# A change to a kernel

A Trainium2 kernel in Tile for eight cores. Each change is traced through the code before it is run; then its result is given, and at the end why.

## The inputs

From the reference program:

~~~python
D_MODEL = 1024
BATCH = 1
SEQ = 1024
DEPTH = 1
GRID_W = 64
CTX_LEN = 256
EPS = 1e-6
F_GROUPS = 4
F_GROUP_DIM = 128
F_WIDTH = F_GROUPS * F_GROUP_DIM
DN_HEADS = 4
DN_DK = 128
DN_DV = 128
DN_WIDTH = DN_HEADS * DN_DV
DN_CONV = 3
DN_CHUNK = 64
MLA_HEADS = 8
MLA_Q_LORA = 384
MLA_KV_LORA = 256
MLA_NOPE = 64
MLA_ROPE = 32
MLA_V = 64
MLA_WIDTH = MLA_HEADS * MLA_V
ROPE_BASE = 10000.0
Q_BLOCK = 128
N_BRANCH = 3
BRANCH_WIDTH = 512
IN_WIDTHS = (F_WIDTH, F_WIDTH,
             DN_HEADS * DN_DK, DN_HEADS * DN_DK, DN_WIDTH, DN_WIDTH, 4 * DN_HEADS,
             MLA_Q_LORA, MLA_KV_LORA, MLA_ROPE, MLA_WIDTH,
             N_BRANCH * D_MODEL)
D_IN = 2 * F_WIDTH + 2 * DN_HEADS * DN_DK + 2 * DN_WIDTH + 4 * DN_HEADS + MLA_Q_LORA + MLA_KV_LORA + MLA_ROPE + MLA_WIDTH + N_BRANCH * D_MODEL
kernel_name = 'hybrid_fourier_deltanet_mla_diffusion_trunk'
_drawn_inputs = setup_float32
def setup_float32(seed: int = 0) -> dict:
    key = jax.random.key(0)
    ks = jax.random.split(key, 24)
    f32 = jnp.float32
    def nrm(k, shape, fan_in):
        return jax.random.normal(k, shape, f32) * (fan_in ** -0.5)
    def gain(k, shape):
        return 1.0 + 0.02 * jax.random.normal(k, shape, f32)
    dt = jnp.exp(jax.random.uniform(ks[10], (DEPTH, 2, DN_HEADS), f32, math.log(1e-3), math.log(1e-1)))
    dn_dt_bias = dt + jnp.log(-jnp.expm1(-dt))
    dn_a_log = jnp.log(jax.random.uniform(ks[11], (DEPTH, 2, DN_HEADS), f32, 1.0, 16.0))
    return {
        'x': jax.random.normal(ks[0], (BATCH, SEQ, D_MODEL), f32),
        'c': jax.random.normal(ks[1], (BATCH, D_MODEL), f32),
        'ctx': jax.random.normal(ks[2], (BATCH, CTX_LEN, D_MODEL), f32),
        'c_ctx': jax.random.normal(ks[3], (D_MODEL,), f32),
        'w_mod': nrm(ks[4], (DEPTH, D_MODEL, 3 * D_MODEL), D_MODEL),
        'b_mod': 0.02 * jax.random.normal(ks[5], (DEPTH, 3 * D_MODEL), f32),
        'g_pre': gain(ks[6], (DEPTH, D_MODEL)),
        'g_post': gain(ks[7], (DEPTH, D_MODEL)),
        'w_in': nrm(ks[8], (DEPTH, D_MODEL, D_IN), D_MODEL),
        'f_w': nrm(ks[9], (DEPTH, F_GROUPS, F_GROUP_DIM, F_GROUP_DIM), F_GROUP_DIM),
        'dn_conv': nrm(ks[12], (DEPTH, DN_CONV, 2 * DN_HEADS * DN_DK + DN_WIDTH), DN_CONV),
        'dn_a_log': dn_a_log,
        'dn_dt_bias': dn_dt_bias,
        'dn_norm': gain(ks[13], (DEPTH, DN_DV)),
        'mla_q_norm': gain(ks[14], (DEPTH, MLA_Q_LORA)),
        'mla_w_uq': nrm(ks[15], (DEPTH, MLA_Q_LORA, MLA_HEADS * (MLA_NOPE + MLA_ROPE)), MLA_Q_LORA),
        'mla_kv_norm': gain(ks[16], (DEPTH, MLA_KV_LORA)),
        'mla_w_ukv': nrm(ks[17], (DEPTH, MLA_KV_LORA, MLA_HEADS * (MLA_NOPE + MLA_V)), MLA_KV_LORA),
        'w_branch': nrm(ks[18], (DEPTH, N_BRANCH, BRANCH_WIDTH, D_MODEL), BRANCH_WIDTH),
        'w_out': nrm(ks[19], (DEPTH, D_MODEL, D_MODEL), D_MODEL),
    }
def setup_float32(seed=0):
    import zlib
    import numpy as np
    out = dict(_drawn_inputs(seed))
    spreads = {}
    factors = {'g_pre': 3.803, 'g_post': 5.822, 'dn_norm': 7.34, 'mla_q_norm': 8.0, 'mla_kv_norm': 8.0}
    for name, (base, spread) in spreads.items():
        noise = np.random.default_rng([zlib.crc32(name.encode()), seed]).standard_normal(out[name].shape)
        drawn = base * np.exp(spread * noise) if base else spread * noise
        out[name] = jnp.asarray(drawn.astype(out[name].dtype))
    for name, factor in factors.items():
        out[name] = (out[name] * factor).astype(out[name].dtype)
    return out
def setup_inputs():
    return {k: jnp.asarray(v).astype(jnp.bfloat16) for k, v in setup_float32(0).items()}
~~~

## The kernel

This version passes the check below. Parts that the changes do not touch are left out, as marked.

~~~python
import numpy as np
import ml_dtypes
import concourse.bass as bass
from concourse import mybir
from concourse.libnrt import PhysicalAddress, TRN2_NUM_CORES_PER_NODE
from concourse.replica_groups import get_dma_mask_from_physical, logical_to_physical_core_id
BF = mybir.dt.bfloat16
F32 = mybir.dt.float32
HF = mybir.dt.float16
ACT = mybir.ActivationFunctionType
ALU = mybir.AluOpType
AX = mybir.AxisListType
MESH = ("core_a", "core_b", "hbm")
GROUPS = [list(range(8))]
O_FAX, O_FAZ, O_Q, O_DZ, O_AB, O_CQ, O_MZ, O_GATE = 0, 512, 1024, 2560, 3072, 3088, 3760, 4272
LEVELS = (1, 2, 4, 8, 16, 32, 64)
def input_shard_spec():
    return {"w_mod": (None, None, MESH), "b_mod": (None, MESH)}
def _tables():
    bf = ml_dtypes.bfloat16
    i = np.arange(128)
    eye = np.eye(128, dtype=np.float32)
# ... lines 23 to 43 left out
    row, col = np.repeat(np.arange(16), 64), np.tile(np.arange(64), 16)
# ... lines 45 to 47 left out
    kt = np.zeros((8, 128, 70), np.float32)
# ... lines 49 to 54 left out
        kt[r, r, 68] = 1.0
# ... lines 56 to 58 left out
DBG = None
def kernel(tc, ins, outs):
    nc = tc.nc
    dbg = DBG or (lambda *a: None)
# ... lines 63 to 75 left out
    with es:
        sb = es.enter_context(tc.sbuf_pool(name="sb", bufs=1))
        wk = es.enter_context(tc.sbuf_pool(name="wk", bufs=2))
        psp = es.enter_context(tc.psum_pool(name="psp", bufs=1))
        def ps(tag, dt=F32):
            return psp.tile([128, 512 if dt == F32 else 1024], dt, name="ps_" + tag, tag=tag, bufs=NB[tag])
        NST = 2
        NB = {"g": 4, "m": 2, "f": 2}
        V, S, G, T, SY = nc.vector, nc.scalar, nc.gpsimd, nc.tensor, nc.sync
        def mm(o, l, r, st, sp):
            return T.matmul(o, l, r, start=st, stop=sp)
        bmd = sb.tile([128, 3], BF, name="bmd")
        cc = sb.tile([128, 2, 8], BF, name="cc")
        SY.dma_start(out=cc[:, 0, :], in_=ins["c"][0].rearrange("(p k) -> p k", p=128))
        SY.dma_start(out=cc[:, 1, :], in_=ins["c_ctx"][:].rearrange("(p k) -> p k", p=128))
        wmod = sb.tile([128, 8, 384], BF, name="wmod", tag="wmsg")
        SY.dma_start(out=wmod[:], in_=ins["w_mod"][0].rearrange("(p k) n -> p k n", p=128))
        SY.dma_start(out=bmd[:], in_=ins["b_mod"][0].rearrange("(a p) -> p a", p=128))
        xo = sb.tile([128, 1024], BF, name="xo")
        SY.dma_start(out=xo[:], in_=x[0, bass.ds(pid * 128, 128), :])
        cb = sb.tile([128, 12 * 128], BF, name="cb")
        SY.dma_start(out=cb[:], in_=d_cbf[bass.ds(dr, 1), :, :].squeeze(0))
        vec = sb.tile([61, 128], BF, name="vec")
# ... lines 99 to 105 left out
        co = sb.tile([36, 1024], BF, name="co")
        spid = S.partition_id()
        for i, (src, a, m, n) in enumerate(((x, 1023, 128, 1024), (x, 128, 128, 1024), (ctx, 255, 32, 256), (ctx, 32, 32, 256))):
            q = (0, 1, 2, 35)[i]
            S.dma_start(out=co[q:q + 1, :], in_=src[0, bass.ds((spid * m + a) % n, 1), :])
        S.dma_start(out=co[3:35, :], in_=ctx[0, bass.ds(spid * 32, 32), :])
        kt = sb.tile([128, 70], F32, name="kt")
        SY.dma_start(out=kt[:], in_=d_kt[bass.ds(pid, 1), :, :].squeeze(0))
        ident = cb[:, 0:128]
        maskY = [cb[:, (1 + l) * 128:(2 + l) * 128] for l in range(7)]
        negN, negT = cb[:, 8 * 128:9 * 128], cb[:, 9 * 128:10 * 128]
        cd, sd = cb[:, 10 * 128:11 * 128], cb[:, 11 * 128:12 * 128]
        ones = sb.tile([128, 128], BF, name="ones")
        V.memset(ones[:], 1.0)
        ones128 = sb.tile([128, 128], BF, name="ones128")
        V.memset(ones128[:], 128.0)
        mhalf = sb.tile([128, 8], F32, name="mhalf")
        V.memset(mhalf[:], -0.5)
        def rsq(o, i, eps):
            V.tensor_scalar(out=o, in0=i, scalar1=eps, scalar2=None, op0=ALU.add)
            G.tensor_tensor(out=o, in0=o, in1=mhalf[:, 0:o.shape[-1]], op=ALU.pow)
        sc_c = sb.tile([128, 8, 2], BF, name="sc_c")
# ... lines 128 to 132 left out
        mod_me = sb.tile([128, 3, 2], F32, name="mod_me")
        V.tensor_tensor(out=mod_me[:], in0=pm[:, 0:6].rearrange("p (a b) -> p a b", b=2),
                        in1=bmd[:].unsqueeze(2).to_broadcast([128, 3, 2]), op=ALU.add)
        ss = sb.tile([128, 2], F32, name="ss")
        V.memset(ss[:, 1:2], 1.0)
        junk = sb.tile([128, 2, 1024], BF, name="junk", tag="plyo")
        S.activation(junk[:, 0, :], xo[:], ACT.Square, accum_out=ss[:, 0:1], scale=1.0 / 32)
        V.tensor_tensor_reduce(out=junk[0:36, 1, :], in0=co[:], in1=co[:], scale=1.0 / 1024, scalar=0.0,
                               op0=ALU.mult, op1=ALU.add, accum_out=ss[0:36, 1:2])
        rr = sb.tile([128, 2], F32, name="rr")
        mod = sb.tile([128, 8, 6], F32, name="mod")
# ... lines 144 to 148 left out
        dgo = sb.tile([128, 2, 128], HF, name="dgo")
# ... lines 150 to 153 left out
        vt = sb.tile([128, 61], F32, name="vt")
        V.tensor_copy(out=vt[:], in_=pv[:, 0:61])
        w_mla = sb.tile([128, 8, 688], BF, name="w_mla", tag="wmo")
        wqkv = sb.tile([128, 8, 1536], BF, name="wqkv", tag="wqpp")
# ... lines 158 to 165 left out
        cf = sb.tile([128, 384], F32, name="cf")
        SY.dma_start(out=cf[:], in_=d_cf[bass.ds(dr, 1), :, :].squeeze(0))
        alg = sb.tile([128, 1], BF, name="alg")
        dtb = sb.tile([128, 1], BF, name="dtb")
        SY.dma_start(out=alg[:], in_=ins["dn_a_log"][0].flatten()[bass.ds(pid, 1)].partition_broadcast(128))
        SY.dma_start(out=dtb[:], in_=ins["dn_dt_bias"][0].flatten()[bass.ds(pid, 1)].partition_broadcast(128))
        triA, triS, onesF = cf[:, 0:128], cf[:, 128:256], cf[:, 256:384]
        wuq = sb.tile([128, 3, 96], BF, name="wuq")
        SY.dma_start(out=wuq[:], in_=ins["mla_w_uq"][0][:, bass.ds(pid * 96, 96)].rearrange("(k p) c -> p k c", p=128))
        wukv = sb.tile([128, 2, 128], BF, name="wukv")
# ... lines 176 to 178 left out
        am = sb.tile([128, 8, 2], F32, name="am")
        V.scalar_tensor_tensor(out=am[:], in0=modv[:, 8:16, :], scalar=1.0,
                               in1=vt[:, 0:8].unsqueeze(2).to_broadcast([128, 8, 2]), op0=ALU.add, op1=ALU.mult)
        bm = modv[:, 0:8, :]
        ggp = sb.tile([128, 8], F32, name="ggp")
        V.tensor_tensor(out=ggp[:], in0=modv[:, 16:24, 0], in1=vt[:, 8:16], op=ALU.mult)
        hTo = sb.tile([128, 8, 164], HF, name="hTo")
        def affine(i, o, src, k, t):
            if i % 2 == 0:
                S.activation(o, src, ACT.Identity, bias=bm[:, k, t:t + 1], scale=am[:, k, t:t + 1])
            else:
                V.tensor_scalar(out=o, in0=src, scalar1=am[:, k, t:t + 1], scalar2=bm[:, k, t:t + 1], op0=ALU.mult, op1=ALU.add)
# ... lines 191 to 214 left out
        sm = sb.tile([128, 3], F32, name="sm")
        V.memset(sm[:], 1.0)
        junk_m = sb.tile([128, 384], BF, name="junk_m")
# ... lines 218 to 221 left out
        lat = sb.tile([128, 6, 128], HF, name="lat")
        lac = sb.tile([32, 3, 128], HF, name="lac")
# ... lines 224 to 226 left out
        V.tensor_scalar(out=lat[:, 3:5, :].rearrange("p a b -> p (a b)"), in0=pk[:, 0:256], scalar1=sm[:, 1:2], scalar2=None, op0=ALU.mult)
        V.tensor_scalar(out=lac[:, 0:2, :].rearrange("p a b -> p (a b)"), in0=pc[0:32, 0:256], scalar1=sm[0:32, 2:3], scalar2=None, op0=ALU.mult)
        V.tensor_copy(out=lac[:, 2, 64:96], in_=pc[0:32, 256:288])
        V.tensor_copy(out=lac[:, 2, 0:16], in_=pc[0:32, 288:304])
        V.tensor_copy(out=lat[:, 5, 0:16], in_=pq[:, 0:16])
        kpe = sb.tile([128, 3, 32], F32, name="kpe")
        V.tensor_copy(out=kpe[:, 0, :], in_=pk[:, 256:288])
# ... lines 234 to 237 left out
        V.tensor_tensor(out=kpe[:, 1, :], in0=kpe[:, 0, :], in1=kt[:, 0:32], op=ALU.mult)
        V.tensor_tensor(out=lat[:, 5, 64:96], in0=kpe[:, 1, :], in1=kpe[:, 2, :], op=ALU.add)
        identh = sb.tile([128, 128], HF, name="identh")
        V.tensor_copy(out=identh[:], in_=ident)
# ... lines 242 to 246 left out
        lat_me = sb.tile([128, 864], HF, name="lat_me")
        V.tensor_copy(out=lat_me[:], in_=ptr[:, 0:864])
        identd = sb.tile([128, 128], BF, name="identd")
        V.tensor_copy(out=identd[:, 0:1], in_=hTo[:, 7, 163:164])
        V.tensor_copy(out=identd[:], in_=ident)
        dcv = sb.tile([128, 36, 128], BF, name="dcv", tag="dckr")
# ... lines 253 to 257 left out
        pre = sb.tile([128, 12, 164], BF, name="pre", tag="plyo")
# ... lines 259 to 268 left out
        qkv_me = sb.tile([128, 8, 486], BF, name="qkv_me", tag="gw")
# ... lines 270 to 276 left out
        wst0 = [sb.tile([128, 8, 512], BF, name="wst", tag="wst", bufs=NST) for _ in range(2)]
        V.tensor_copy(out=wst0[0][:, 0, 0:1], in_=lat_me[:, 0:1])
        V.tensor_copy(out=wst0[1][:, 0, 0:1], in_=qkv_me[:, 7, 0:1])
        w_fax = sb.tile([128, 8, 512], BF, name="w_fax", tag="fax")
        V.tensor_copy(out=w_fax[:, 0, 0:1], in_=qkv_me[:, 7, 0:1])
        qtab = sb.tile([96, 2048], HF, name="qtab")
        SY.dma_start(out=qtab[64:96, :], in_=d_qt[:, :])
        fw = sb.tile([128, 4, 128], BF, name="fw")
        dft = sb.tile([128, 8, 256], BF, name="dft")
        wst = list(wst0) + [None] * 7
        w_cols = (O_FAZ, O_DZ, O_MZ) + tuple(O_GATE + j * 512 for j in range(6))
        def load_gate(j):
            if wst[j] is None:
                wst[j] = sb.tile([128, 8, 512], BF, name="wst", tag="wst", bufs=NST)
            SY.dma_start(out=wst[j][:], in_=w_in[0, :, w_cols[j]:w_cols[j] + 512].rearrange("(k p) c -> p k c", p=128))
            if j == 1:
                SY.dma_start(out=w_fax[:], in_=w_in[0, :, 0:512].rearrange("(k p) c -> p k c", p=128))
            if j == 3:
                SY.dma_start(out=fw[:], in_=ins["f_w"][0].rearrange("g c d -> c g d"))
                SY.dma_start(out=dft[:].rearrange("p t c -> p (t c)"), in_=d_dft[bass.ds(pid, 1), :, :].squeeze(0))
        load_gate(0)
        load_gate(1)
        lat_all = sb.tile([128, 8, 864], HF, name="lat_all", tag="late")
        qkv_all = sb.tile([128, 8, 486], BF, name="qkv_all", tag="qall")
        with tc.collective(replica_groups=GROUPS, shared_outs=[lat_all[:], qkv_all[:]], sems=2) as c_:
            i0 = c_.remote_dma_broadcast_einops(lat_all[:], lat_me[:], remote_sem=c_.sems[0], repeat="R p f -> S p R f")
            i1 = c_.remote_dma_broadcast_einops(qkv_all[:], qkv_me[:], remote_sem=c_.sems[1], rearrange="R p S c -> S p R c")
            c_.wait_inc(c_.sems[0], i0, acquire=[lat_all[:]])
            c_.wait_inc(c_.sems[1], i1, acquire=[qkv_all[:]])
        dbg("lat_all", lat_all[:])
        def gather(o, i, pat, kind="repeat"):
            with tc.collective(replica_groups=GROUPS, shared_outs=[o], sems=1) as c:
                (r,) = c.sems
                inc_ = c.remote_dma_broadcast_einops(o, i, remote_sem=r, **{kind: pat})
                c.wait_inc(r, inc_, acquire=[o])
        CH = ((0, 1), (2, 3, 4, 5), (6, 7, 8, 9))
        vdr = V.partition_id() // 4
# ... lines 314 to 316 left out
        zs = sb.tile([128, 12, 128], BF, name="zs")
        sg = sb.tile([128, 24, 128], BF, name="sg", tag="wmsg")
        fill_q = []
        def gate_unit(st, j, c):
# ... lines 321 to 328 left out
            if j < 3:
                tz = sb.tile([128, 4, 128], BF, name="tz", bufs=2)
# ... lines 331 to 337 left out
        def fax_unit(st, h):
            if h == 0:
                st["p"] = ps("f")
            for k in range(4 * h, 4 * h + 4):
                mm(st["p"][:], hTo[:, k, 1:129], w_fax[:, k, :], k == 0, k == 7)
            if h == 0:
                return
            fax_me = sb.tile([128, 512], BF, name="fax_me", tag="faxme")
            S.copy(fax_me[:], st["p"][:])
            shared["fax"] = fax_all = sb.tile([128, 8, 512], BF, name="fax_all", tag="fax")
            gather(fax_all[:], fax_me[:], "R p f -> S p R f")
        def queue_gate(j):
            st = {}
            for c in range(4):
                fill_q.append(lambda c=c: gate_unit(st, j, c))
        def queue_fax():
            st = {}
            for h in range(2):
                fill_q.append(lambda h=h: fax_unit(st, h))
        def fill(n):
            for _ in range(n):
                if fill_q:
                    fill_q.pop(0)()
# ... lines 361 to 365 left out
        wuqb, wukvb = wuq, wukv
        wuq = sb.tile([128, 3, 96], HF, name="wuqh")
        wukv = sb.tile([128, 2, 128], HF, name="wukvh")
# ... lines 369 to 372 left out
        wrot = sb.tile([128, 3, 2, 2, 8], HF, name="wrot")
# ... lines 374 to 377 left out
        qT = sb.tile([97, 1024], HF, name="qT")
        kT = sb.tile([97, 1280], HF, name="kT")
        vx = sb.tile([128, 10, 65], BF, name="vx")
        G.memset(kT[96:97, :], 64.0)
        V.memset(vx[:, :, 64:65], 1.0)
        for hf in range(2):
# ... lines 384 to 396 left out
            rt = wk.tile([96, 512], HF, name="rt", bufs=1)
# ... lines 398 to 402 left out
        S.copy(kT[0:64, 1024:1280], p[0:64, 0:256])
        G.tensor_copy(out=kT[64:96, 0:1024].rearrange("p (r c) -> p r c", r=8), in_=lat_all[64:96, :, 640:768])
        G.tensor_copy(out=kT[64:96, 1024:1280].rearrange("p (r c) -> p r c", r=8), in_=lat_all[64:96, :, 832:864])
        ctl = sb.tile([128, 2, 256], HF, name="ctl", tag="faxme")
        for k in range(2):
            G.tensor_copy(out=ctl[:, k, :].rearrange("p (r c) -> p r c", r=8), in_=lat_all[:, :, 768 + k * 32:800 + k * 32])
        abc = sb.tile([16, 256], HF, name="abc")
        V.tensor_copy(out=abc[:].rearrange("p (r c) -> p r c", r=8), in_=lat_all[0:16, :, 832:864])
        sel = sb.tile([16, 2], HF, name="sel")
        V.tensor_copy(out=sel[:], in_=kt[0:16, 68:70])
        p = ps("g")
        for n in range(10):
            lh = abc[:, n * 128:(n + 1) * 128] if n < 2 else lat_all[0:16, n - 2, 640:768]
            mm(p[:, 2 * n:2 * n + 2], lh, sel[:], True, True)
        gb = sb.tile([128, 10, 2], F32, name="gb")
        gbn = p[:, 0:20].rearrange("p (n c) -> p n c", c=2)
        for n in range(10):
            i = n + vdr * (1 - 2 * n) if n < 2 else n + vdr * (11 - 2 * n)
            V.tensor_copy(out=gb[:, n:n + 1, :], in_=gbn[:, bass.ds(i, 1), :])
        gg = sb.tile([128, 6, 10], F32, name="gg")
        z, g_, beta = gg[:, 0, :], gg[:, 1, :], gg[:, 2, :]
        V.tensor_scalar(out=z, in0=gb[:, :, 0], scalar1=dtb[:], scalar2=None, op0=ALU.add)
        V.scalar_tensor_tensor(out=gg[:, 3, :], in0=z, scalar=-1.0, in1=z, op0=ALU.mult, op1=ALU.max)
        S.activation(gg[:, 3, :], gg[:, 3, :], ACT.Exp, scale=-1.0)
        S.activation(gg[:, 3, :], gg[:, 3, :], ACT.Ln, bias=1.0)
        V.scalar_tensor_tensor(out=g_, in0=z, scalar=0.0, in1=gg[:, 3, :], op0=ALU.max, op1=ALU.add)
        ea = sb.tile([128, 1], F32, name="ea")
        S.activation(ea[:], alg[:], ACT.Exp)
        V.tensor_scalar(out=g_, in0=g_, scalar1=ea[:], scalar2=-1.0, op0=ALU.mult, op1=ALU.mult)
        S.activation(beta, gb[:, :, 1], ACT.Tanh, scale=0.5)
        V.tensor_scalar(out=beta, in0=beta, scalar1=0.5, scalar2=0.5, op0=ALU.mult, op1=ALU.add)
        dbg("gg", gg[:, 0:4, :])
        def values(b0, bn):
            p = ps("g")
            for b in range(bn):
                for k in range(2):
                    lh = lat_all[:, b, 384 + k * 128:512 + k * 128] if b0 == 0 else ctl[:, k, b * 128:(b + 1) * 128]
                    mm(p[:, b * 64:(b + 1) * 64], lh, wukv[:, k, 64:128], k == 0, k == 1)
            S.copy(vx[:, b0:b0 + bn, 0:64], p[:, 0:bn * 64].rearrange("p (b c) -> p b c", c=64))
        values(0, 8)
        values(8, 2)
        nmx = sb.tile([128, 8, 3], F32, name="nmx")
        nm1 = sb.tile([128, 8], BF, name="nm1")
        def row_max(t):
            for e, (a, b) in enumerate(((0, 512), (512, 1024), (1024, 1280))):
                p = ps("m")
                mm(p[:, 0:b - a], qT[0:96, t * 128:(t + 1) * 128], kT[0:96, a:b], True, True)
                V.reduce_max(out=nmx[:, t, e:e + 1], in_=p[:, 0:b - a], axis=AX.X)
        qkv = sb.tile([128, 3, 1280], BF, name="qkv")
        qa4 = qkv_all[:].rearrange("p r (s c) -> p r s c", s=3)
        for n in range(10):
            dst = qkv[:, :, n * 128:(n + 1) * 128]
            if n < 2:
                V.tensor_copy(out=dst.rearrange("p s (r c) -> p r s c", r=4), in_=qa4[:, bass.ds(4 * n + vdr * (4 - 8 * n), 4), :, 130:162])
# ... lines 457 to 460 left out
        rqk = sb.tile([128, 2, 10], F32, name="rqk")
        cf3 = sb.tile([128, 3, 10], F32, name="cf3")
        eg = sb.tile([128, 4, 10], F32, name="eg")
        S32 = sb.tile([128, 128], F32, name="S32")
        V.memset(S32[:], 0.0)
        Sbf = [sb.tile([128, 128], BF, name=f"Sbf{n}") for n in range(11)]
        V.memset(Sbf[0][:], 0.0)
        o_sl = sb.tile([128, 8, 128], BF, name="o_sl")
        nat = sb.tile([128, 3, 10, 128], BF, name="nat", tag="qall")
        Nm, at, Tb = nat[:, 0], nat[:, 1], nat[:, 2]
        Tt = sb.tile([128, 10, 128], BF, name="Tt")
        Yb = sb.tile([128, 10, 128], BF, name="Yb")
        kr = sb.tile([128, 10, 4, 128], BF, name="kr", tag="dckr")
        gw = sb.tile([128, 10, 3, 128], BF, name="gw", tag="gw")
        nWU, nMT = gw[:, :, 0:2, :], gw[:, :, 2, :]
        qe = sb.tile([128, 10, 128], BF, name="qe")
        gA = sb.tile([128, 10, 128], F32, name="gA")
        ex = {}
        def tri_sums():
            p = ps("g")
            mm(p[:, 0:10], triA, g_, True, True)
            mm(p[:, 10:20], triS, g_, True, True)
            mm(p[:, 20:30], onesF, g_, True, True)
            S.activation(eg[:, 0:3, :].rearrange("p a b -> p (a b)"), p[:, 0:30], ACT.Exp)
            for n in range(10):
                S.mul(gA[:, n, :], triA, g_[:, n:n + 1])
        def norms(gi):
            chs = CH[gi]
            w, c0, lo, hi = len(chs) * 128, chs[0] * 128, chs[0], chs[-1] + 1
            p = ps("g")
            sq = sb.tile([128, 2, 512], BF, name="sq", bufs=2)
            S.activation(sq[:, :, 0:w], qkv[:, 0:2, c0:c0 + w], ACT.Square)
            for s in range(2):
                for e, n in enumerate(chs):
                    mm(p[:, s * 10 + n:s * 10 + n + 1], sq[:, s, e * 128:(e + 1) * 128], (ones128, ones)[s][:, 0:1], True, True)
            for s, ep in ((1, 1e-6), (0, 128e-6)):
                V.tensor_scalar(out=rqk[:, s, lo:hi], in0=p[:, s * 10 + lo:s * 10 + hi], scalar1=ep, scalar2=None, op0=ALU.add)
                G.tensor_tensor(out=rqk[:, s, lo:hi], in0=rqk[:, s, lo:hi], in1=mhalf[:, 0:hi - lo], op=ALU.pow)
            V.tensor_tensor(out=cf3[:, 2, lo:hi], in0=rqk[:, 1, lo:hi], in1=beta[:, lo:hi], op=ALU.mult)
            V.tensor_tensor(out=cf3[:, 0, lo:hi], in0=cf3[:, 2, lo:hi], in1=rqk[:, 1, lo:hi], op=ALU.mult)
            V.tensor_tensor(out=cf3[:, 1, lo:hi], in0=cf3[:, 0, lo:hi], in1=eg[:, 0, lo:hi], op=ALU.mult)
        def decays(gi):
            chs = CH[gi]
            nn, w = len(chs), len(chs) * 128
            ex[gi] = sb.tile([128, 2, 4, 128], BF, name="ex", bufs=2)
            for s in range(2):
                p = ps("g")
                for e, n in enumerate(chs):
                    sl = slice(e * 128, (e + 1) * 128)
                    if s == 0:
                        mm(p[:, sl], gA[:, n, :], triS, True, False)
                    else:
                        mm(p[:, sl], triS, gA[:, n, :], True, False)
                    mm(p[:, sl], ident, (negN, negT)[s], False, True)
                S.activation(ex[gi][:, s, 0:nn, :], p[:, 0:w].rearrange("p (n c) -> p n c", c=128), ACT.Exp)
        def products(gi):
            chs = CH[gi]
            nn, w, lo, hi = len(chs), len(chs) * 128, chs[0], chs[-1] + 1
            pN, pT = ps("g"), ps("g")
            for e, n in enumerate(chs):
                sl = slice(e * 128, (e + 1) * 128)
                kc, qc = qkv[:, 1, n * 128:(n + 1) * 128], qkv[:, 0, n * 128:(n + 1) * 128]
                mm(pN[:, sl], kc, kc, True, True)
                mm(pT[:, sl], kc, qc, True, True)
            for e, n in enumerate(chs):
                V.scalar_tensor_tensor(out=Nm[:, n, :], in0=pN[:, e * 128:(e + 1) * 128], scalar=cf3[:, 0, n:n + 1],
                                       in1=ex[gi][:, 0, e, :], op0=ALU.mult, op1=ALU.mult)
            V.tensor_tensor(out=Nm[:, lo:hi, :], in0=Nm[:, lo:hi, :], in1=ident.unsqueeze(1).to_broadcast([128, nn, 128]), op=ALU.add)
            V.tensor_tensor(out=at[:, lo:hi, :], in0=pT[:, 0:w].rearrange("p (n c) -> p n c", c=128), in1=ex[gi][:, 1, 0:nn, :], op=ALU.mult)
        fill(4)
        row_max(0)
        tri_sums()
        fill(2)
        row_max(1)
        norms(0)
        norms(1)
        norms(2)
        decays(0)
        fill(2)
        row_max(2)
        decays(1)
        products(0)
        row_max(3)
        fill(1)
        decays(2)
        products(1)
        row_max(4)
        fill(1)
        products(2)
        row_max(5)
        fill(2)
        row_max(6)
        row_max(7)
        V.tensor_reduce(out=nm1[:], in_=nmx[:], axis=AX.X, op=ALU.max, negate=True)
        pPt = sb.tile([128, 10, 1024], BF, name="pPt", tag="wqpp")
        pP = [pPt[:, n, :] for n in range(10)]
        m_sl = sb.tile([128, 8, 64], BF, name="m_sl")
        rz = sb.tile([128, 8], F32, name="rz")
        m_all = sb.tile([128, 8, 64], BF, name="m_all")
        def max_rows():
            for hf in range(2):
                p = ps("m")
                for t in range(4):
                    mm(p[96:97, t * 128:(t + 1) * 128], nm1[:, hf * 4 + t:hf * 4 + t + 1], ident, True, True)
                S.mul(qT[96:97, hf * 512:(hf + 1) * 512], p[96:97, :], 1.0 / 64)
        def probs(kb, hf):
            p = ps("m")
            mm(p[:], kT[:, kb * 128:(kb + 1) * 128], qT[:, hf * 512:(hf + 1) * 512], True, True)
            S.activation(pP[kb][:, hf * 512:(hf + 1) * 512], p[:], ACT.Exp)
        def attend(hf):
            p = ps("m")
            for t in range(4):
                q0 = (hf * 4 + t) * 128
                for kb in range(10):
                    mm(p[:, t * 65:t * 65 + 65], pP[kb][:, q0:q0 + 128], vx[:, kb, :], kb == 0, kb == 9)
            pv3 = p[:, 0:260].rearrange("p (t c) -> p t c", c=65)
            V.reciprocal(rz[:, hf * 4:hf * 4 + 4], pv3[:, :, 64])
            V.tensor_tensor(out=m_sl[:, hf * 4:hf * 4 + 4, :], in0=pv3[:, :, 0:64],
                            in1=rz[:, hf * 4:hf * 4 + 4].unsqueeze(2).to_broadcast([128, 4, 64]), op=ALU.mult)
            if hf:
                gather(m_all[:], m_sl[:], "R p S c -> S p R c", kind="rearrange")
# ... lines 582 to 584 left out
        def att(n):
            for _ in range(n):
                if att_q:
                    att_q.pop(0)()
        w_out = sb.tile([128, 8, 1024], BF, name="w_out", tag="wmo")
        cT, cB = None, None
        for l in range(7):
            Y = Yb if l else Tt
            for gi, chs in enumerate(CH):
                nn = len(chs)
                w, lo, hi = nn * 128, chs[0], chs[-1] + 1
# ... lines 596 to 602 left out
            for gi, chs in enumerate(CH):
# ... lines 604 to 609 left out
                if l:
                    p = ps("g")
                    for e, n in enumerate(chs):
                        mm(p[:, e * 128:(e + 1) * 128], cB[:, n, :], Y[:, n, :], True, True)
                    S.copy(Tt[:, lo:hi, :], p[:, 0:w].rearrange("p (n c) -> p n c", c=128))
                if l < 6:
                    V.tensor_copy(out=Tb[:, lo:hi, :], in_=pB[:, 0:w].rearrange("p (n c) -> p n c", c=128))
            cT, cB = Tt, Tb
            if l in (1, 2, 3, 4, 5):
                for n in (2 * l - 2, 2 * l - 1):
                    p = ps("g", BF)
                    for s in range(3):
                        T.transpose(p[:, s * 128:(s + 1) * 128], qkv[:, s, n * 128:(n + 1) * 128], ident)
                    S.activation(kr[:, n, 0, :], p[:, 128:256], ACT.Copy, scale=cf3[:, 1, n:n + 1])
                    V.tensor_scalar(out=kr[:, n, 1, :], in0=p[:, 256:384], scalar1=cf3[:, 2, n:n + 1], scalar2=None, op0=ALU.mult)
                    V.tensor_scalar(out=kr[:, n, 2, :], in0=p[:, 128:256], scalar1=eg[:, 1, n:n + 1], scalar2=None, op0=ALU.mult)
                    V.tensor_scalar(out=kr[:, n, 3, :], in0=p[:, 0:128], scalar1=eg[:, 0, n:n + 1], scalar2=-1.0, op0=ALU.mult, op1=ALU.mult)
            att(2)
            fill(1)
            if l == 3:
                V.tensor_copy(out=w_out[:, 0, 0:1], in_=Yb[:, 9, 0:1])
                SY.dma_start(out=w_out[:], in_=ins["w_out"][0].rearrange("(k p) c -> p k c", p=128))
        att(99)
        wball = sb.tile([128, 3, 4, 1024], BF, name="wball", tag="wqpp")
        wbr = [wball[:, b] for b in range(3)]
        def load_branch(b, after):
            V.tensor_copy(out=wbr[b][:, 0, 0:1], in_=after)
            SY.dma_start(out=wbr[b], in_=ins["w_branch"][0, b].rearrange("(k p) c -> p k c", p=128))
        late = sb.tile([128, 8, 864], BF, name="late", tag="late")
        lf = late[:].rearrange("p a b -> p (a b)")
        yT = sb.tile([128, 12, 128], BF, name="yT")
        cfw = sb.tile([128, 2, 4, 128], BF, name="cfw")
        pq_ = lf[:, 5632:6656].rearrange("p (a b) -> p a b", b=256)
        def filter_weights(j):
            p = ps("f")
            mm(p[:], (cd, sd)[j], fw[:].rearrange("p g d -> p (g d)"), True, True)
            S.copy(cfw[:, j, :, :], p[:].rearrange("p (g d) -> p g d", d=128))
        def row_dft(st, gI):
            e = gI % 2
            if e == 0:
                st["p"] = ps("f")
            for t in range(8):
                mm(st["p"][:, e * 256:(e + 1) * 256], shared["fax"][:, t, gI * 128:(gI + 1) * 128], dft[:, t, :], t == 0, t == 7)
            if e:
                V.tensor_copy(out=pq_[:, gI - 1:gI + 1, :], in_=st["p"][:].rearrange("p (e c) -> p e c", c=256))
        def filtered():
            p = ps("f")
            for gI in range(4):
                for j in range(2):
                    mm(p[:, gI * 128:(gI + 1) * 128], cfw[:, j, gI, :], pq_[:, gI, j * 128:(j + 1) * 128], j == 0, j == 1)
            V.tensor_tensor(out=yT[:, 0:4, :], in0=p[:].rearrange("p (g c) -> p g c", c=128), in1=zs[:, 0:4, :], op=ALU.mult)
# ... lines 661 to 663 left out
        def prep(a):
            p = ps("g")
            for e in range(2):
                mm(p[:, e * 256:e * 256 + 256], cT[:, a + e, :], kr[:, a + e, 0:2, :].rearrange("p a c -> p (a c)"), True, True)
            S.copy(nWU[:, a:a + 2, :, :], p[:].rearrange("p (n s c) -> p n s c", n=2, s=2))
# ... lines 669 to 711 left out
        o_all = sb.tile([128, 8, 128], BF, name="o_all")
        dbg("S", Sbf[2][:])
        gather(o_all[:], o_sl[:], "R p S c -> S p R c", kind="rearrange")
        fill(99)
        gbc = lf[:, 0:1024]
        dgg = lf[:, 1024:2048].rearrange("p (a b) -> p a b", b=128)
        ggl = sb.tile([128, 8], F32, name="ggl")
        V.tensor_copy(out=ggl[:, 0:1], in_=S32[:, 0:1])
        V.tensor_copy(out=ggl[:], in_=ggp[:])
# ... lines 721 to 726 left out
        V.tensor_tensor(out=yT[:, 8:12, :], in0=p[:, 0:512].rearrange("p (a b) -> p a b", b=128), in1=zs[:, 8:12, :], op=ALU.mult)
        br = sb.tile([128, 3, 8, 128], BF, name="br", tag="wgbr")
        mg = lf[:, 2048:3072].rearrange("p (a b) -> p a b", b=128)
        def branch(b):
            for h2 in range(2):
                p = ps("f" if b == 0 else "m")
                hs = slice(h2 * 4, h2 * 4 + 4)
                for c in range(4):
                    for k in range(4):
                        a = (h2 * 4 + c) * 128
                        mm(p[:, c * 128:(c + 1) * 128], wbr[b][:, k, a:a + 128], yT[:, b * 4 + k, :], k == 0, k == 3)
                V.scalar_tensor_tensor(out=br[:, b, hs, :], in0=sg[:, b * 8 + h2 * 4:b * 8 + h2 * 4 + 4, :], scalar=1.0,
                                       in1=p[:].rearrange("p (a b) -> p a b", b=128), op0=ALU.add, op1=ALU.mult)
                if b == 2:
                    V.tensor_tensor(out=br[:, 0, hs, :], in0=br[:, 0, hs, :], in1=br[:, 2, hs, :], op=ALU.add)
                elif b == 1:
                    V.tensor_tensor(out=mg[:, hs, :], in0=br[:, 0, hs, :], in1=br[:, 1, hs, :], op=ALU.add)
        branch(0)
        branch(2)
        for hf in range(2):
            p = ps("f")
            mm(p[:], ones[:], dgg[:, hf * 4:hf * 4 + 4, :].rearrange("p a b -> p (a b)"), True, True)
            S.copy(gbc[:, hf * 512:(hf + 1) * 512], p[:])
        os_ = lf[:, 4096:4608].rearrange("p (a b) -> p a b", b=128)
        V.tensor_tensor(out=os_, in0=o_all[:, 0:4, :], in1=o_all[:, 4:8, :], op=ALU.add)
        so = sb.tile([128, 4], F32, name="so")
        for j in range(4):
            if j % 2:
                S.activation(junk_m[:, 0:128], os_[:, j, :], ACT.Square, accum_out=so[:, j:j + 1], scale=128.0 ** -0.5)
            else:
                V.tensor_tensor_reduce(out=junk_m[:, 128:256], in0=os_[:, j, :], in1=os_[:, j, :], scale=1.0 / 128, scalar=0.0,
                                       op0=ALU.mult, op1=ALU.add, accum_out=so[:, j:j + 1])
        rsq(so[:], so[:], 1e-6)
        dso = lf[:, 4608:5120].rearrange("p (a b) -> p a b", b=128)
        V.tensor_tensor(out=dso, in0=ident.unsqueeze(1).to_broadcast([128, 4, 128]), in1=so[:].unsqueeze(2).to_broadcast([128, 4, 128]), op=ALU.mult)
        p = ps("g")
        for j in range(4):
            mm(p[:, j * 128:(j + 1) * 128], os_[:, j, :], dso[:, j, :], True, True)
        V.scalar_tensor_tensor(out=yT[:, 4:8, :], in0=p[:].rearrange("p (a b) -> p a b", b=128), scalar=vt[:, 19:20],
                               in1=zs[:, 4:8, :], op0=ALU.mult, op1=ALU.mult)
        dbg("yT", yT[:])
        branch(1)
        sy = sb.tile([128, 2], F32, name="sy")
        py = [ps("m"), ps("m")]
        for hf in range(2):
            for k in range(8):
                mm(py[hf][:], mg[:, k, :], w_out[:, k, hf * 512:(hf + 1) * 512], k == 0, k == 7)
            S.activation(lf[:, 5120:5632], py[hf][:], ACT.Square, accum_out=sy[:, hf:hf + 1], scale=1.0 / 32)
        ry = sb.tile([128, 1], F32, name="ry")
        V.tensor_tensor(out=ry[:], in0=sy[:, 0:1], in1=sy[:, 1:2], op=ALU.add)
        rsq(ry[:], ry[:], 16e-6)
        yo = sb.tile([128, 1024], F32, name="yo", tag="plyo")
        fin = [lf[:, 3072 + hf * 512:3584 + hf * 512] for hf in range(2)]
        fall = [sb.tile([128, 8, 512], BF, name="fall", tag="wst", bufs=NST) for _ in range(2)]
        for t in fall:
            G.memset(t[:], 0.0)
        for hf in range(2):
            cs = slice(hf * 512, (hf + 1) * 512)
            V.scalar_tensor_tensor(out=yo[:, cs], in0=py[hf][:], scalar=ry[:], in1=gbc[:, cs], op0=ALU.mult, op1=ALU.mult)
            V.tensor_tensor(out=fin[hf], in0=yo[:, cs], in1=xo[:, cs], op=ALU.add)
        with tc.collective(replica_groups=GROUPS, shared_outs=[fall[0][:], fall[1][:]], sems=2) as c_:
            for arm in tc.SwitchCoreId([mybir.EngineType.Pool], n=TRN2_NUM_CORES_PER_NODE):
                me = arm.logical % 8
# ... lines 790 to 794 left out
                if me == 0:
                    n = sum(get_dma_mask_from_physical(logical_to_physical_core_id(arm.logical + r), root).bit_count() for r in range(8))
                    for hf in range(2):
                        c_.wait_inc(c_.sems[hf], n, acquire=[fall[hf][:]])
        for hf in range(2):
            (SY, S)[hf].dma_start(out=out[0][:, hf * 512:(hf + 1) * 512].rearrange("(r p) f -> p r f", p=128), in_=fall[hf][:])
~~~

## The check

Each version is built for the chip and then run in the instruction-level simulator with its race detector on. The run must end, and the outputs must be finite and agree with the reference within bounds. A version can fail by a data race, a semaphore race, a deadlock, NaN or inf, wrong values, a read of memory that it has not written, or a refusal by the build. The simulator fills memory that was never written with NaN and refuses most reads of bytes that still belong to an earlier tile. Tile gives a tile its slot at its first write; tiles of one tag take their slots in the order in which the code first writes them, while other ready work may be reordered; a deadlock over slots is found when the kernel is built.

## Change 1, to the kernel above

~~~diff
--- before.py
+++ after.py
@@ -363,6 +363,32 @@
         queue_fax()
         for j in range(2, 9):
             queue_gate(j)
+        abc = sb.tile([16, 256], HF, name="abc")
+        V.tensor_copy(out=abc[:].rearrange("p (r c) -> p r c", r=8), in_=lat_all[0:16, :, 832:864])
+        sel = sb.tile([16, 2], HF, name="sel")
+        V.tensor_copy(out=sel[:], in_=kt[0:16, 68:70])
+        p = ps("g")
+        for n in range(10):
+            lh = abc[:, n * 128:(n + 1) * 128] if n < 2 else lat_all[0:16, n - 2, 640:768]
+            mm(p[:, 2 * n:2 * n + 2], lh, sel[:], True, True)
+        gb = sb.tile([128, 10, 2], F32, name="gb")
+        gbn = p[:, 0:20].rearrange("p (n c) -> p n c", c=2)
+        for n in range(10):
+            i = n + vdr * (1 - 2 * n) if n < 2 else n + vdr * (11 - 2 * n)
+            V.tensor_copy(out=gb[:, n:n + 1, :], in_=gbn[:, bass.ds(i, 1), :])
+        gg = sb.tile([128, 6, 10], F32, name="gg")
+        z, g_, beta = gg[:, 0, :], gg[:, 1, :], gg[:, 2, :]
+        V.tensor_scalar(out=z, in0=gb[:, :, 0], scalar1=dtb[:], scalar2=None, op0=ALU.add)
+        V.scalar_tensor_tensor(out=gg[:, 3, :], in0=z, scalar=-1.0, in1=z, op0=ALU.mult, op1=ALU.max)
+        S.activation(gg[:, 3, :], gg[:, 3, :], ACT.Exp, scale=-1.0)
+        S.activation(gg[:, 3, :], gg[:, 3, :], ACT.Ln, bias=1.0)
+        V.scalar_tensor_tensor(out=g_, in0=z, scalar=0.0, in1=gg[:, 3, :], op0=ALU.max, op1=ALU.add)
+        ea = sb.tile([128, 1], F32, name="ea")
+        S.activation(ea[:], alg[:], ACT.Exp)
+        V.tensor_scalar(out=g_, in0=g_, scalar1=ea[:], scalar2=-1.0, op0=ALU.mult, op1=ALU.mult)
+        S.activation(beta, gb[:, :, 1], ACT.Tanh, scale=0.5)
+        V.tensor_scalar(out=beta, in0=beta, scalar1=0.5, scalar2=0.5, op0=ALU.mult, op1=ALU.add)
+        dbg("gg", gg[:, 0:4, :])
         wuqb, wukvb = wuq, wukv
         wuq = sb.tile([128, 3, 96], HF, name="wuqh")
         wukv = sb.tile([128, 2, 128], HF, name="wukvh")
@@ -406,32 +432,6 @@
         ctl = sb.tile([128, 2, 256], HF, name="ctl", tag="faxme")
         for k in range(2):
             G.tensor_copy(out=ctl[:, k, :].rearrange("p (r c) -> p r c", r=8), in_=lat_all[:, :, 768 + k * 32:800 + k * 32])
-        abc = sb.tile([16, 256], HF, name="abc")
-        V.tensor_copy(out=abc[:].rearrange("p (r c) -> p r c", r=8), in_=lat_all[0:16, :, 832:864])
-        sel = sb.tile([16, 2], HF, name="sel")
-        V.tensor_copy(out=sel[:], in_=kt[0:16, 68:70])
-        p = ps("g")
-        for n in range(10):
-            lh = abc[:, n * 128:(n + 1) * 128] if n < 2 else lat_all[0:16, n - 2, 640:768]
-            mm(p[:, 2 * n:2 * n + 2], lh, sel[:], True, True)
-        gb = sb.tile([128, 10, 2], F32, name="gb")
-        gbn = p[:, 0:20].rearrange("p (n c) -> p n c", c=2)
-        for n in range(10):
-            i = n + vdr * (1 - 2 * n) if n < 2 else n + vdr * (11 - 2 * n)
-            V.tensor_copy(out=gb[:, n:n + 1, :], in_=gbn[:, bass.ds(i, 1), :])
-        gg = sb.tile([128, 6, 10], F32, name="gg")
-        z, g_, beta = gg[:, 0, :], gg[:, 1, :], gg[:, 2, :]
-        V.tensor_scalar(out=z, in0=gb[:, :, 0], scalar1=dtb[:], scalar2=None, op0=ALU.add)
-        V.scalar_tensor_tensor(out=gg[:, 3, :], in0=z, scalar=-1.0, in1=z, op0=ALU.mult, op1=ALU.max)
-        S.activation(gg[:, 3, :], gg[:, 3, :], ACT.Exp, scale=-1.0)
-        S.activation(gg[:, 3, :], gg[:, 3, :], ACT.Ln, bias=1.0)
-        V.scalar_tensor_tensor(out=g_, in0=z, scalar=0.0, in1=gg[:, 3, :], op0=ALU.max, op1=ALU.add)
-        ea = sb.tile([128, 1], F32, name="ea")
-        S.activation(ea[:], alg[:], ACT.Exp)
-        V.tensor_scalar(out=g_, in0=g_, scalar1=ea[:], scalar2=-1.0, op0=ALU.mult, op1=ALU.mult)
-        S.activation(beta, gb[:, :, 1], ACT.Tanh, scale=0.5)
-        V.tensor_scalar(out=beta, in0=beta, scalar1=0.5, scalar2=0.5, op0=ALU.mult, op1=ALU.add)
-        dbg("gg", gg[:, 0:4, :])
         def values(b0, bn):
             p = ps("g")
             for b in range(bn):
@@ -443,11 +443,11 @@
         values(8, 2)
         nmx = sb.tile([128, 8, 3], F32, name="nmx")
         nm1 = sb.tile([128, 8], BF, name="nm1")
-        def row_max(t):
-            for e, (a, b) in enumerate(((0, 512), (512, 1024), (1024, 1280))):
-                p = ps("m")
-                mm(p[:, 0:b - a], qT[0:96, t * 128:(t + 1) * 128], kT[0:96, a:b], True, True)
-                V.reduce_max(out=nmx[:, t, e:e + 1], in_=p[:, 0:b - a], axis=AX.X)
+        def row_max(t, e):
+            a, b = ((0, 512), (512, 1024), (1024, 1280))[e]
+            p = ps("m")
+            mm(p[:, 0:b - a], qT[0:96, t * 128:(t + 1) * 128], kT[0:96, a:b], True, True)
+            V.reduce_max(out=nmx[:, t, e:e + 1], in_=p[:, 0:b - a], axis=AX.X)
         qkv = sb.tile([128, 3, 1280], BF, name="qkv")
         qa4 = qkv_all[:].rearrange("p r (s c) -> p r s c", s=3)
         for n in range(10):
@@ -499,20 +499,20 @@
             V.tensor_tensor(out=cf3[:, 2, lo:hi], in0=rqk[:, 1, lo:hi], in1=beta[:, lo:hi], op=ALU.mult)
             V.tensor_tensor(out=cf3[:, 0, lo:hi], in0=cf3[:, 2, lo:hi], in1=rqk[:, 1, lo:hi], op=ALU.mult)
             V.tensor_tensor(out=cf3[:, 1, lo:hi], in0=cf3[:, 0, lo:hi], in1=eg[:, 0, lo:hi], op=ALU.mult)
-        def decays(gi):
+        def decays(gi, s):
             chs = CH[gi]
             nn, w = len(chs), len(chs) * 128
-            ex[gi] = sb.tile([128, 2, 4, 128], BF, name="ex", bufs=2)
-            for s in range(2):
-                p = ps("g")
-                for e, n in enumerate(chs):
-                    sl = slice(e * 128, (e + 1) * 128)
-                    if s == 0:
-                        mm(p[:, sl], gA[:, n, :], triS, True, False)
-                    else:
-                        mm(p[:, sl], triS, gA[:, n, :], True, False)
-                    mm(p[:, sl], ident, (negN, negT)[s], False, True)
-                S.activation(ex[gi][:, s, 0:nn, :], p[:, 0:w].rearrange("p (n c) -> p n c", c=128), ACT.Exp)
+            if s == 0:
+                ex[gi] = sb.tile([128, 2, 4, 128], BF, name="ex", bufs=2)
+            p = ps("g")
+            for e, n in enumerate(chs):
+                sl = slice(e * 128, (e + 1) * 128)
+                if s == 0:
+                    mm(p[:, sl], gA[:, n, :], triS, True, False)
+                else:
+                    mm(p[:, sl], triS, gA[:, n, :], True, False)
+                mm(p[:, sl], ident, (negN, negT)[s], False, True)
+            S.activation(ex[gi][:, s, 0:nn, :], p[:, 0:w].rearrange("p (n c) -> p n c", c=128), ACT.Exp)
         def products(gi):
             chs = CH[gi]
             nn, w, lo, hi = len(chs), len(chs) * 128, chs[0], chs[-1] + 1
@@ -527,30 +527,17 @@
                                        in1=ex[gi][:, 0, e, :], op0=ALU.mult, op1=ALU.mult)
             V.tensor_tensor(out=Nm[:, lo:hi, :], in0=Nm[:, lo:hi, :], in1=ident.unsqueeze(1).to_broadcast([128, nn, 128]), op=ALU.add)
             V.tensor_tensor(out=at[:, lo:hi, :], in0=pT[:, 0:w].rearrange("p (n c) -> p n c", c=128), in1=ex[gi][:, 1, 0:nn, :], op=ALU.mult)
-        fill(4)
-        row_max(0)
-        tri_sums()
-        fill(2)
-        row_max(1)
-        norms(0)
-        norms(1)
-        norms(2)
-        decays(0)
-        fill(2)
-        row_max(2)
-        decays(1)
-        products(0)
-        row_max(3)
-        fill(1)
-        decays(2)
-        products(1)
-        row_max(4)
-        fill(1)
-        products(2)
-        row_max(5)
-        fill(2)
-        row_max(6)
-        row_max(7)
+        rm_q = [lambda t=t, e=e: row_max(t, e) for t in range(8) for e in range(3)]
+        F1 = lambda: fill(1)
+        order = [F1, F1, F1, F1, tri_sums, lambda: norms(0), lambda: norms(1), F1, lambda: decays(0, 0), lambda: decays(0, 1), lambda: norms(2), F1,
+                 lambda: products(0), lambda: decays(1, 0), F1, lambda: decays(1, 1), F1, lambda: products(1), F1,
+                 lambda: decays(2, 0), F1, lambda: decays(2, 1), F1, lambda: products(2), F1, F1]
+        for i, f in enumerate(order):
+            f()
+            if rm_q:
+                rm_q.pop(0)()
+        while rm_q:
+            rm_q.pop(0)()
         V.tensor_reduce(out=nm1[:], in_=nmx[:], axis=AX.X, op=ALU.max, negate=True)
         pPt = sb.tile([128, 10, 1024], BF, name="pPt", tag="wqpp")
         pP = [pPt[:, n, :] for n in range(10)]
@@ -586,6 +573,10 @@
             for _ in range(n):
                 if att_q:
                     att_q.pop(0)()
+        krs = sb.tile([128, 10, 4], F32, name="krs")
+        for i, src in enumerate((cf3[:, 1, :], cf3[:, 2, :], eg[:, 1, :])):
+            G.tensor_copy(out=krs[:, :, i], in_=src)
+        G.tensor_scalar(out=krs[:, :, 3], in0=eg[:, 0, :], scalar1=-1.0, scalar2=None, op0=ALU.mult)
         w_out = sb.tile([128, 8, 1024], BF, name="w_out", tag="wmo")
         cT, cB = None, None
         for l in range(7):
@@ -613,17 +604,15 @@
                         mm(p[:, e * 128:(e + 1) * 128], cB[:, n, :], Y[:, n, :], True, True)
                     S.copy(Tt[:, lo:hi, :], p[:, 0:w].rearrange("p (n c) -> p n c", c=128))
                 if l < 6:
-                    V.tensor_copy(out=Tb[:, lo:hi, :], in_=pB[:, 0:w].rearrange("p (n c) -> p n c", c=128))
+                    (S.copy if gi == 0 else V.tensor_copy)(out=Tb[:, lo:hi, :], in_=pB[:, 0:w].rearrange("p (n c) -> p n c", c=128))
             cT, cB = Tt, Tb
             if l in (1, 2, 3, 4, 5):
                 for n in (2 * l - 2, 2 * l - 1):
                     p = ps("g", BF)
-                    for s in range(3):
-                        T.transpose(p[:, s * 128:(s + 1) * 128], qkv[:, s, n * 128:(n + 1) * 128], ident)
-                    S.activation(kr[:, n, 0, :], p[:, 128:256], ACT.Copy, scale=cf3[:, 1, n:n + 1])
-                    V.tensor_scalar(out=kr[:, n, 1, :], in0=p[:, 256:384], scalar1=cf3[:, 2, n:n + 1], scalar2=None, op0=ALU.mult)
-                    V.tensor_scalar(out=kr[:, n, 2, :], in0=p[:, 128:256], scalar1=eg[:, 1, n:n + 1], scalar2=None, op0=ALU.mult)
-                    V.tensor_scalar(out=kr[:, n, 3, :], in0=p[:, 0:128], scalar1=eg[:, 0, n:n + 1], scalar2=-1.0, op0=ALU.mult, op1=ALU.mult)
+                    for i, s in enumerate((1, 2, 1, 0)):
+                        T.transpose(p[:, i * 128:(i + 1) * 128], qkv[:, s, n * 128:(n + 1) * 128], ident)
+                    V.tensor_tensor(out=kr[:, n, :, :], in0=p[:, 0:512].rearrange("p (s c) -> p s c", s=4),
+                                    in1=krs[:, n, :].unsqueeze(2).to_broadcast([128, 4, 128]), op=ALU.mult)
             att(2)
             fill(1)
             if l == 3:
@@ -741,12 +730,6 @@
                     V.tensor_tensor(out=br[:, 0, hs, :], in0=br[:, 0, hs, :], in1=br[:, 2, hs, :], op=ALU.add)
                 elif b == 1:
                     V.tensor_tensor(out=mg[:, hs, :], in0=br[:, 0, hs, :], in1=br[:, 1, hs, :], op=ALU.add)
-        branch(0)
-        branch(2)
-        for hf in range(2):
-            p = ps("f")
-            mm(p[:], ones[:], dgg[:, hf * 4:hf * 4 + 4, :].rearrange("p a b -> p (a b)"), True, True)
-            S.copy(gbc[:, hf * 512:(hf + 1) * 512], p[:])
         os_ = lf[:, 4096:4608].rearrange("p (a b) -> p a b", b=128)
         V.tensor_tensor(out=os_, in0=o_all[:, 0:4, :], in1=o_all[:, 4:8, :], op=ALU.add)
         so = sb.tile([128, 4], F32, name="so")
@@ -759,6 +742,12 @@
         rsq(so[:], so[:], 1e-6)
         dso = lf[:, 4608:5120].rearrange("p (a b) -> p a b", b=128)
         V.tensor_tensor(out=dso, in0=ident.unsqueeze(1).to_broadcast([128, 4, 128]), in1=so[:].unsqueeze(2).to_broadcast([128, 4, 128]), op=ALU.mult)
+        branch(0)
+        branch(2)
+        for hf in range(2):
+            p = ps("f")
+            mm(p[:], ones[:], dgg[:, hf * 4:hf * 4 + 4, :].rearrange("p a b -> p (a b)"), True, True)
+            S.copy(gbc[:, hf * 512:(hf + 1) * 512], p[:])
         p = ps("g")
         for j in range(4):
             mm(p[:, j * 128:(j + 1) * 128], os_[:, j, :], dso[:, j, :], True, True)
@@ -768,22 +757,23 @@
         branch(1)
         sy = sb.tile([128, 2], F32, name="sy")
         py = [ps("m"), ps("m")]
-        for hf in range(2):
-            for k in range(8):
-                mm(py[hf][:], mg[:, k, :], w_out[:, k, hf * 512:(hf + 1) * 512], k == 0, k == 7)
-            S.activation(lf[:, 5120:5632], py[hf][:], ACT.Square, accum_out=sy[:, hf:hf + 1], scale=1.0 / 32)
+        for kk in range(2):
+            for hf in range(2):
+                for k in range(4 * kk, 4 * kk + 4):
+                    mm(py[hf][:], mg[:, k, :], w_out[:, k, hf * 512:(hf + 1) * 512], k == 0, k == 7)
+        S.activation(lf[:, 5120:5632], py[0][:], ACT.Square, accum_out=sy[:, 0:1], scale=1.0 / 32)
+        S.activation(lf[:, 5120:5632], py[1][:], ACT.Square, accum_out=sy[:, 1:2], scale=1.0 / 32)
         ry = sb.tile([128, 1], F32, name="ry")
         V.tensor_tensor(out=ry[:], in0=sy[:, 0:1], in1=sy[:, 1:2], op=ALU.add)
         rsq(ry[:], ry[:], 16e-6)
-        yo = sb.tile([128, 1024], F32, name="yo", tag="plyo")
+        yo = sb.tile([128, 1024], BF, name="yo", tag="plyo")
         fin = [lf[:, 3072 + hf * 512:3584 + hf * 512] for hf in range(2)]
         fall = [sb.tile([128, 8, 512], BF, name="fall", tag="wst", bufs=NST) for _ in range(2)]
-        for t in fall:
-            G.memset(t[:], 0.0)
-        for hf in range(2):
-            cs = slice(hf * 512, (hf + 1) * 512)
-            V.scalar_tensor_tensor(out=yo[:, cs], in0=py[hf][:], scalar=ry[:], in1=gbc[:, cs], op0=ALU.mult, op1=ALU.mult)
-            V.tensor_tensor(out=fin[hf], in0=yo[:, cs], in1=xo[:, cs], op=ALU.add)
+        V.scalar_tensor_tensor(out=yo[:, 0:512], in0=py[0][:], scalar=ry[:], in1=gbc[:, 0:512], op0=ALU.mult, op1=ALU.mult)
+        S.activation(yo[:, 512:1024], py[1][:], ACT.Copy, scale=ry[:])
+        V.tensor_tensor(out=fin[0], in0=yo[:, 0:512], in1=xo[:, 0:512], op=ALU.add)
+        V.tensor_tensor(out=yo[:, 512:1024], in0=yo[:, 512:1024], in1=gbc[:, 512:1024], op=ALU.mult)
+        V.tensor_tensor(out=fin[1], in0=yo[:, 512:1024], in1=xo[:, 512:1024], op=ALU.add)
         with tc.collective(replica_groups=GROUPS, shared_outs=[fall[0][:], fall[1][:]], sems=2) as c_:
             for arm in tc.SwitchCoreId([mybir.EngineType.Pool], n=TRN2_NUM_CORES_PER_NODE):
                 me = arm.logical % 8
~~~

### Trace

1. Hunks in diff order.
- The abc/sel/gb/gg block moves ahead of the HF copies of `wuq`/`wukv`. It touches PSUM tag "g" and reads `lat_all`, `kt`, `vdr`, `dtb`, `alg`.
- `row_max(t)` becomes `row_max(t, e)`, one "m" tile per call.
- `decays(gi)` becomes `decays(gi, s)`; `ex[gi]` (bufs=2) is made at s == 0.
- The schedule becomes `rm_q` and `order`.
- A new tile `krs` [128,10,4] F32 is filled on gpsimd.
- `Tb` for gi == 0 is copied by `S.copy`.
- `kr` uses four transposes into one BF "g" bank and one `tensor_tensor`.
- `branch(0)`, `branch(2)` and the `gbc` loop move below `dso`.
- The `py` matmuls interleave in two k halves, and the squares come afterwards.
- `yo` becomes BF in tag "plyo".
- `G.memset(t[:], 0.0)` on both `fall` tiles (tag "wst") goes away, and the last elementwise operations are split.

2. Does the moved block read anything too early? `lat_all` is acquired by `c_.wait_inc(c_.sems[0], i0, acquire=[lat_all[:]])` above it. `kt`, `dtb` and `alg` are loaded long before, and `vdr = V.partition_id() // 4` stands earlier. `abc` is written before the matmuls for n = 0, 1; n = 2 reads `lat_all[0:16, 0, 640:768]`, and n = 9 reads rank 7. The later copy out of `p` into `kT[0:64, 1024:1280]` uses a `p` bound in lines left out. That it is rebound there cannot be read directly, but the old code needed it bound there too, because the block stood after that copy.

3. Does the new order keep producers first? Positions 1 to 4 are F1 and 5 is `tri_sums`, which writes `eg` and `gA`. Positions 6 and 7 are norms(0) and norms(1), 9 and 10 are decays(0,0) and (0,1), and 11 is norms(2). products(0) at 13 has `cf3` and both halves of `ex[0]`. decays(1,0) is 14, decays(1,1) is 16 and products(1) is 18. decays(2,0) at 20 takes a third `ex` tile in two slots; `ex[0]` was last read by products(0) at 13, so its release does not depend on anything later. decays(2,1) is 22 and products(2) is 24. No cycle arises.

4. Is every `nmx` column written before `tensor_reduce`? `rm_q` has 8 × 3 = 24 entries: first (0,0), a middle one (4,0), last (7,2). `order` has 26 entries, each popping one, so the queue is empty after entry 24. All 24 columns precede the reduction. Fills before it count 4 + 9 = 13 against 12 before, so one gate unit is issued earlier. `gate_unit` is partly left out. The visible fax unit keeps one "f" tile over two consecutive queue entries, and apart from the fills nothing in `order` takes "f".

5. Are the `krs` columns right? Column 0 is `cf3[:, 1]`, 1 is `cf3[:, 2]`, 2 is `eg[:, 1]`, 3 is -`eg[:, 0]`. The transposes take s = 1, 2, 1, 0, that is k, v, k, q. These match the four removed lines. All `krs` operands are in SBUF, which gpsimd needs. The bank receives 4 × 128 × 2 = 1024 bytes, and each transpose writes an even unit-step run. The Vector instruction has one PSUM tensor input and one SBUF input, within the Trainium skill's PSUM limit of one PSUM tensor input. Last trip, l = 5: n = 8 and 9. Complete.

6. `S.copy` for gi == 0 reads PSUM and writes BF in SBUF, a legal ScalarE path. `nc.scalar.copy` takes out and in operands; the keyword names used are the ones `tensor_copy` takes, and no line contradicts them.

7. Do the moved branches clobber `lf`? `os_` is 4096:4608, `dso` 4608:5120, `dgg` 1024:2048, `gbc` 0:1024 and `mg` 2048:3072: disjoint. `branch(1)` adds `br[:, 0]` after `branch(2)` has folded into it, as before. `so` and `dso` need only `o_all`.

8. Interleaved `py`: the sequence is bank 0 k 0..3, bank 1 k 0..3, bank 0 k 4..7, bank 1 k 4..7. `start` is only at k == 0 and clears one bank, so the other bank's partial sum survives. The two groups lie in different banks because they are two live "m" tiles.

9. Final arithmetic: first half (py0·ry)·gbc + xo. Second half: `S.activation(... ACT.Copy, scale=ry[:])` writes yo, then times gbc, then plus xo. The formulas agree. BF `yo` adds roundings near 2^-9; "plyo" keeps its 4096-byte slot because `junk` has that size.

10. Who writes `fall` before `in_=fall[hf][:]` is read? The tail is
`if me == 0:` … `c_.wait_inc(c_.sems[hf], n, acquire=[fall[hf][:]])`
and then, outside any arm, `(SY, S)[hf].dma_start(out=..., in_=fall[hf][:])`.
On core 0, `n` sums over r = 0..7 towards `root`, so eight writes land in `fall[hf]` and the wait covers them. On cores 1 to 7 no wait is made. The mask takes a single `root`, and only `me == 0` expects arrivals. Lines 790 to 794 are left out and hold the send.

11. Could the sends fill every core's `fall`? If they did, cores 1 to 7 would need a wait of their own before the DMA, and the printed lines give them none. So either nothing arrives there, or it arrives unordered with the read. With the root count in view, the first reading holds.

12. What then lies in `fall` on core 1? Formerly `G.memset(t[:], 0.0)` wrote all 8 × 512 elements of each tile on every core, so the unconditional DMA read zeros. Now no local instruction writes `fall`. Its slots are the two "wst" slots (NST = 2), last holding gate weights loaded by `load_gate`. The DMA on cores 1 to 7 therefore reads bytes that still belong to an earlier `wst` tile.

13. Do `lat_all` and `fax_all`, also without a memset, close this? They are broadcast to all ranks, and every core waits with `acquire`. `fall` on cores 1 to 7 has neither, so the comparison does not help. Whether naming it in `shared_outs` counts as a write cannot be seen; no bytes are written by it.

14. Ranking: steps 2 to 9 give no fault. Step 12 holds on every schedule for seven of eight cores: the closing DMA reads tile memory without a writer. The forecast is a refusal of that read. The remaining doubt is whether `shared_outs` marks the tile as owned and written, in which case the stale finite bytes on non-root cores would do no harm.

Verdict before the run: it reads memory that it has not written, or goes out of bounds (chance of passing: 22 in 100).

### Result

The version read memory that it had not written, or went out of bounds.

~~~text
concourse.bass_interp.WorkerFailure: Worker process crashed during simulation: 5 (exit code 1), 6 (exit code 1), 7 (exit code 1), 8 (exit code 1)
Worker 5 raised RuntimeError: Attempt to read data for sbuf tensor fall_2220 (id: 130) accessed memory that's potentially conflicting with
- wst_1722 (line 290, id: 117)
(The other workers' errors are in this exception's `raised`, and on stderr.)
~~~

## Trying a fix

Step 12 of the trace found this fault: the closing `dma_start` reads `fall` (`fall_2220`, id 130) where the "wst" slot still belongs to an earlier gate tile, `wst_1722` (id 117). The message names workers 5 to 8; worker 5 raised the printed error. The removed `G.memset(t[:], 0.0)` was the local writer.

~~~diff
--- before.py
+++ after.py
@@ -770,4 +770,6 @@
         fin = [lf[:, 3072 + hf * 512:3584 + hf * 512] for hf in range(2)]
         fall = [sb.tile([128, 8, 512], BF, name="fall", tag="wst", bufs=NST) for _ in range(2)]
+        for t in fall:
+            G.memset(t[:], 0.0)
         V.scalar_tensor_tensor(out=yo[:, 0:512], in0=py[0][:], scalar=ry[:], in1=gbc[:, 0:512], op0=ALU.mult, op1=ALU.mult)
         S.activation(yo[:, 512:1024], py[1][:], ACT.Copy, scale=ry[:])
~~~

The two memsets again take both "wst" slots after their last gate readers and write every byte that the closing `dma_start` reads on cores without arrivals. They stand before the collective, as in the passing version, and take no extra space. What remains is a second fault that the read hid: the keyword call of `S.copy`, the shared "g" bank of four transposes, or the rounding of BF `yo`. The run reached the end of the kernel, so the build accepts those forms. Chance of passing: 88 in 100.

The patched version passed the check.

The pass confirms that the missing writer was the fault and that the rest of change 1 holds together in the simulator; no hunk was tested alone, and the patched version was not run on a chip. The patch cures the fault: cores without arrivals now copy defined zeros to `out`. Which cores those are rests on lines 790 to 794, which are left out. It takes back one part of the change, the removal of the two full-tile memsets on G before the last collective. The printed lines show no second place to mend.

## Why change 1 failed

The deciding rule is the check's: most reads of bytes that still belong to an earlier tile are refused, and this DMA's read was. In the passing kernel the G memsets protected the closing DMAs; a padded count can hold such a DMA but writes no bytes. `fax_all` also reuses a slot, but its `repeat=` push fills it on every rank. A chip would likely copy stale weights into those cores' `out`; whether anything uses that output is not printed.

The trace in hindsight. The forecast was right, and step 12 decided it. Step 10's "On cores 1 to 7 no wait is made" is false: the arms' counts are joined, and the padded total, the largest over the arms, holds the DMA after the join. Step 11's "the printed lines give them none" is false for the same reason; the fault is missing data, not a missing wait. Step 10's "eight writes land" is a guess: lines 790 to 794, which hold the send, are left out. Step 13's "has neither" is at least half false: the crashed workers lacked the data, but the padded count is still waited for. Step 12's "on cores 1 to 7" and step 14's "seven of eight cores" rested on the left-out send; the message lists four crashed workers. The result settles step 13's doubt: `shared_outs` does not make the tile written. The patched version, which writes both tiles locally again, passed.

To carry over. When a memset of a collective's destination is removed, check on each core, including those that receive nothing, who writes every byte before an unconditional later read; an announced or padded wait writes nothing.
